# A change to a kernel

A Trainium2 kernel in Tile for eight cores. Each change is traced through the code before it is run; then its result is given, and at the end why.

## The reference

~~~python
import math
import jax, jax.numpy as jnp
from jax import lax
import numpy as np
D_MODEL = 1024
BATCH = 1
SEQ = 2048
DEPTH = 1
HEAD_DIM = 64
SB_HEADS = 8
SB_WIDTH = SB_HEADS * HEAD_DIM
DIFF_HEADS = 4
DIFF_QK_WIDTH = DIFF_HEADS * 2 * HEAD_DIM
DIFF_V_DIM = 2 * HEAD_DIM
DIFF_WIDTH = DIFF_HEADS * DIFF_V_DIM
BLOCK_Q = 128
NORM_EPS = 1e-6
SPLIT_SIZES = (SB_WIDTH, SB_WIDTH, SB_WIDTH, SB_WIDTH,
               DIFF_QK_WIDTH, DIFF_QK_WIDTH, DIFF_WIDTH, DIFF_WIDTH,
               D_MODEL, D_MODEL)
IN_COLS = sum(SPLIT_SIZES)
kernel_name = "stickbreak_diffattn_gated_hybrid"
def rms_norm(x, g):
    x32 = x.astype(jnp.float32)
    y = x32 * lax.rsqrt(jnp.mean(x32 * x32, axis=-1, keepdims=True) + NORM_EPS)
    return (y * g.astype(jnp.float32)).astype(x.dtype)
def split_cols(proj):
    parts, off = [], 0
    for n in SPLIT_SIZES:
        parts.append(proj[..., off:off + n])
        off += n
    return parts
def alibi_slopes(n_heads):
    return jnp.asarray(np.array([2.0 ** (-8.0 * (h + 1) / n_heads) for h in range(n_heads)], dtype=np.float32))
def to_blocks(t):
    B, S = t.shape[:2]
    t = t.reshape((B, S // BLOCK_Q, BLOCK_Q) + t.shape[2:])
    return jnp.moveaxis(t, 1, 0)
def from_blocks(t):
    t = jnp.moveaxis(t, 0, 1)
    return t.reshape((t.shape[0], t.shape[1] * t.shape[2]) + t.shape[3:])
def stick_breaking_attention(q, k, v):
    S, D = q.shape[1], q.shape[-1]
    scale = D ** -0.5
    kpos = jnp.arange(S)
    starts = jnp.arange(S // BLOCK_Q) * BLOCK_Q
    def block(args):
        q_blk, start = args
        z = jnp.einsum('bqhd,bkhd->bhqk', q_blk, k, preferred_element_type=jnp.float32) * scale
        qpos = start + jnp.arange(BLOCK_Q)
        mask = kpos[None, :] < qpos[:, None]
        neg_log_1m_beta = jnp.where(mask, jax.nn.softplus(z), 0.0)
        suffix = lax.cumsum(neg_log_1m_beta, axis=3, reverse=True) - neg_log_1m_beta
        log_a = jax.nn.log_sigmoid(z) - suffix
        a = jnp.where(mask, jnp.exp(log_a), 0.0)
        return jnp.einsum('bhqk,bkhd->bqhd', a.astype(v.dtype), v)
    out = lax.map(block, (to_blocks(q), starts))
    return from_blocks(out)
def differential_attention(q, k, v, slopes, lam):
    S, D = q.shape[1], q.shape[-1]
    scale = D ** -0.5
    kpos = jnp.arange(S)
    starts = jnp.arange(S // BLOCK_Q) * BLOCK_Q
    def block(args):
        q_blk, start = args
        s = jnp.einsum('bqhmd,bkhmd->bhmqk', q_blk, k, preferred_element_type=jnp.float32) * scale
        qpos = start + jnp.arange(BLOCK_Q)
        dist = (qpos[:, None] - kpos[None, :]).astype(jnp.float32)
        bias = -slopes[:, None, None, None] * dist
        s = jnp.where(dist >= 0, s + bias, -jnp.inf)
        p = jax.nn.softmax(s, axis=-1)
        attn = p[:, :, 0] - lam * p[:, :, 1]
        return jnp.einsum('bhqk,bkhe->bqhe', attn.astype(v.dtype), v)
    out = lax.map(block, (to_blocks(q), starts))
    return from_blocks(out)
def setup_float32(seed: int = 0) -> dict:
    key = jax.random.key(0)
    ks = jax.random.split(key, 14)
    f32 = jnp.float32
    nrm = lambda k, shape, s: jax.random.normal(k, shape, f32) * s
    return {
        "x": nrm(ks[0], (BATCH, SEQ, D_MODEL), 1.0),
        "pre_norm_g": 1.0 + nrm(ks[1], (DEPTH, D_MODEL), 0.02),
        "w_in": nrm(ks[2], (DEPTH, D_MODEL, IN_COLS), D_MODEL ** -0.5),
        "b_gate": nrm(ks[3], (DEPTH, 2 * D_MODEL), 0.02),
        "lambda_q1": nrm(ks[4], (DEPTH, HEAD_DIM), 0.1),
        "lambda_k1": nrm(ks[5], (DEPTH, HEAD_DIM), 0.1),
        "lambda_q2": nrm(ks[6], (DEPTH, HEAD_DIM), 0.1),
        "lambda_k2": nrm(ks[7], (DEPTH, HEAD_DIM), 0.1),
        "subln_g": 1.0 + nrm(ks[8], (DEPTH, DIFF_V_DIM), 0.02),
        "w_o_sb": nrm(ks[9], (DEPTH, SB_WIDTH, D_MODEL), SB_WIDTH ** -0.5),
        "w_o_diff": nrm(ks[10], (DEPTH, DIFF_WIDTH, D_MODEL), DIFF_WIDTH ** -0.5),
        "w_out": nrm(ks[11], (DEPTH, D_MODEL, D_MODEL), D_MODEL ** -0.5),
        "post_norm_g": 1.0 + nrm(ks[12], (DEPTH, D_MODEL), 0.02),
    }
def reference_float32(x, pre_norm_g, w_in, b_gate, lambda_q1, lambda_k1, lambda_q2, lambda_k2,
              subln_g, w_o_sb, w_o_diff, w_out, post_norm_g):
    B, S, _ = x.shape
    slopes = alibi_slopes(DIFF_HEADS)
    for layer in range(DEPTH):
        h = rms_norm(x, pre_norm_g[layer])
        proj = jnp.einsum('bsd,de->bse', h, w_in[layer])
        (sb_q, sb_k, sb_v, sb_z, df_q, df_k, df_v, df_z, g_sb, g_df) = split_cols(proj)
        sb_out = stick_breaking_attention(
            sb_q.reshape(B, S, SB_HEADS, HEAD_DIM),
            sb_k.reshape(B, S, SB_HEADS, HEAD_DIM),
            sb_v.reshape(B, S, SB_HEADS, HEAD_DIM)).reshape(B, S, SB_WIDTH)
        y_sb = jnp.einsum('bse,ed->bsd', sb_out * jax.nn.silu(sb_z), w_o_sb[layer])
        lambda_init = 0.8 - 0.6 * math.exp(-0.3 * layer)
        lam = (jnp.exp(jnp.sum(lambda_q1[layer] * lambda_k1[layer]).astype(jnp.float32))
               - jnp.exp(jnp.sum(lambda_q2[layer] * lambda_k2[layer]).astype(jnp.float32))
               + lambda_init)
        df_out = differential_attention(
            df_q.reshape(B, S, DIFF_HEADS, 2, HEAD_DIM),
            df_k.reshape(B, S, DIFF_HEADS, 2, HEAD_DIM),
            df_v.reshape(B, S, DIFF_HEADS, DIFF_V_DIM), slopes, lam)
        df_out = (rms_norm(df_out, subln_g[layer]) * (1.0 - lambda_init)).reshape(B, S, DIFF_WIDTH)
        y_df = jnp.einsum('bse,ed->bsd', df_out * jax.nn.silu(df_z), w_o_diff[layer])
        gates = jax.nn.sigmoid(jnp.concatenate([g_sb, g_df], axis=-1) + b_gate[layer])
        merged = gates[..., :D_MODEL] * y_sb + gates[..., D_MODEL:] * y_df
        out = jnp.einsum('bsd,de->bse', merged, w_out[layer])
        x = x + rms_norm(out, post_norm_g[layer])
    return x
_drawn_inputs = setup_float32
def setup_float32(seed=0):
    import zlib
    import numpy as np
    out = dict(_drawn_inputs(seed))
    spreads = {}
    factors = {'b_gate': 8.0,
     'lambda_k1': 3.14,
     'lambda_q2': 3.304,
     'subln_g': 4.951,
     'post_norm_g': 4.086}
    for name, (base, spread) in spreads.items():
        noise = np.random.default_rng([zlib.crc32(name.encode()), seed]).standard_normal(out[name].shape)
        drawn = base * np.exp(spread * noise) if base else spread * noise
        out[name] = __import__('jax').numpy.asarray(drawn.astype(out[name].dtype))
    for name, factor in factors.items():
        out[name] = (out[name] * factor).astype(out[name].dtype)
    return out
def setup_inputs():
    return {k: jnp.asarray(v).astype(jnp.bfloat16) for k, v in setup_float32(0).items()}
def reference(**inputs):
    out = reference_float32(**{k: v.astype(jnp.float32) for k, v in inputs.items()})
    return jax.tree.map(lambda v: v.astype(jnp.bfloat16), out)
~~~

## The kernel

This version passes the check below.

~~~python
import contextlib
import itertools
from types import SimpleNamespace
import numpy as np
import concourse.bass as bass
from concourse import mybir
from concourse.libnrt import PhysicalAddress
from concourse.replica_groups import get_dma_mask_from_physical, logical_to_physical_core_id
AF = mybir.ActivationFunctionType
ALU = mybir.AluOpType
AX = mybir.AxisListType
BF = mybir.dt.bfloat16
F16 = mybir.dt.float16
F32 = mybir.dt.float32
I32 = mybir.dt.int32
GROUPS = [list(range(8))]
NEG = -30000.0
EPS = 1e-6
SAFE_BITS = int(np.float32(48.0).view(np.int32))
def input_shard_spec():
    return {}
def _const_table():
    i = np.arange(128)
    l, j = i[:, None], i[None, :]
    eye = (l == j).astype(np.float32)
    tri = (l >= j).astype(np.float32)
    shift = (l == j - 1).astype(np.float32) - eye
    carry = ((l == 127) & (j == 0)).astype(np.float32)
    last = np.broadcast_to(l == 127, (128, 128)).astype(np.float32)
    m_sb = (l < j).astype(np.float32)
    m_inc = (l <= j).astype(np.float32)
    m_dr = np.where(j > l, NEG, 0.0)
    return np.concatenate([eye, tri, shift, carry, last, m_sb, m_inc, m_dr], 1).astype(np.float16)
def _aug_table():
    pos = np.arange(2048)
    lo, hi, one, zero = pos % 128, pos // 128 * 128, np.ones(2048), np.zeros(2048)
    per_core = []
    for core in range(8):
        s = 2.0 ** (-2.0 * (core // 2 + 1))
        k = np.stack([one, s * lo, s * hi, one, one])
        q = np.stack([zero, one, one, -s * lo, -s * hi])
        per_core.append(np.concatenate([k, q], 1))
    return np.stack(per_core).astype(np.float16)
def _chunks(blocks):
    pairs = [(b, kb) for b in blocks for kb in range(b, -1, -1)]
    return [pairs[i:i + 4] for i in range(0, len(pairs), 4)]
PIECES = {1: 2, 0: 4}
CH = {1: _chunks(range(8, 16)), 0: _chunks((7, 0, 6, 1, 5, 2, 4, 3))}
def kernel(tc, ins, outs):
    nc = tc.nc
    E = mybir.EngineType
    pid = nc.sync.partition_id()
    x, w_in = ins["x"], ins["w_in"]
    out = outs[0]
    ctab = nc.inline_tensor(_const_table())
    atab = nc.inline_tensor(_aug_table())
    es = contextlib.ExitStack()
    with es:
        cst = es.enter_context(tc.sbuf_pool(name="cst", bufs=1))
        wk = es.enter_context(tc.sbuf_pool(name="wk", bufs=2))
        rowp = tc.sbuf_pool(name="rowp", bufs=1)
        rp = rowp.__enter__()
        ct = cst.tile([128, 8, 128], F16, name="ct")
        nc.scalar.dma_start(out=ct[:, 0, :], in_=ctab[:, 0:128])
        eye, tri, shift, carry, last, m_sb, m_inc, m_dr = (ct[:, i, :] for i in range(8))
        pg = cst.tile([128, 8], BF, name="pg")
        nc.scalar.dma_start(out=pg[:], in_=ins["pre_norm_g"][0, :].rearrange("(d p) -> p d", p=128))
        sg = cst.tile([128, 128], BF, name="sg")
        nc.scalar.dma_start(out=sg[:], in_=ins["subln_g"][0:1, :].to_broadcast([128, 128]))
        lamv = cst.tile([128, 4, 64], BF, name="lamv")
        xin = cst.tile([128, 2, 1024], BF, name="xin")
        for h in range(2):
            nc.sync.dma_start(out=xin[:, h, :], in_=x[0, bass.ds(pid * 128 + h * 1024, 128), :])
        wz = [rp.tile([128, 8, 512], BF, name=f"wz{i}") for i in range(2)]
        wg = [cst.tile([128, 2, 8, 512], BF, name=f"wg{i}") for i in range(2)]
        wqk = cst.tile([128, 8, 256], BF, name="wqk")
        wv = cst.tile([128, 8, 128], BF, name="wv")
        w_r = w_in[0].rearrange("(d p) c -> p d c", p=128)
        for i, c0 in enumerate((1536, 3584)):
            nc.sync.dma_start(out=wz[i][:], in_=w_r[:, :, c0:c0 + 512])
        for i, c0 in enumerate((2048, 0, 2560, 512)):
            nc.sync.dma_start(out=wqk[:, :, i * 64:i * 64 + 64], in_=w_r[:, :, bass.ds(pid * 64 + c0, 64)])
        kT = cst.tile([128, 2048], F16, name="kT")
        qT = cst.tile([128, 2048], F16, name="qT")
        kS = cst.tile([128, 2048], F16, name="kS")
        qS = cst.tile([128, 2048], F16, name="qS")
        sqt = cst.tile([128, 4, 512], BF, name="sqt")
        own = cst.tile([128, 2, 8, 128], BF, name="own")
        hTs = [cst.tile([128, 8, 8, 128], BF, name=f"hT{h}") for h in range(2)]
        eyeb = cst.tile([128, 128], BF, name="eyeb")
        nc.vector.tensor_copy(eyeb[:], eye)
        epsc = cst.tile([128, 2], F32, name="epsc")
        nc.vector.memset(epsc[:, 0:1], EPS)
        nc.vector.memset(epsc[:, 1:2], 4 * EPS)
        pgf = cst.tile([128, 8], F32, name="pgf")
        zro = cst.tile([128, 8], F32, name="zro")
        nc.vector.memset(zro[:], 0.0)
        bd = cst.tile([128, 2, 128], BF, name="bd")
        vtx = cst.tile([128, 16, 64], BF, name="vtx")
        vrx = cst.tile([128, 16, 64], BF, name="vrx")
        vs = cst.tile([128, 16, 65], F16, name="vs")
        dv = cst.tile([128, 16, 65], F16, name="dv")
        va = cst.tile([128, 16, 129], BF, name="va")
        G = cst.tile([128, 16, 17], F32, name="G")
        gT = cst.tile([128, 16, 256], F16, name="gT")
        zs = cst.tile([128, 2, 512], BF, name="zs")
        zd = cst.tile([128, 2, 4, 128], BF, name="zd")
        lam = cst.tile([128, 4], F32, name="lam")
        bg = cst.tile([128, 16], BF, name="bg")
        bgf = cst.tile([128, 16], F32, name="bgf")
        png = cst.tile([128, 1024], BF, name="png")
        mx = cst.tile([128, 8], F32, name="mx")
        mxb = cst.tile([128, 1], BF, name="mxb")
        ssl = cst.tile([128, 1], F32, name="ssl")
        with tc.psum_pool(name="pp", bufs=1, reuse_waits="tile") as pp:
            turn = itertools.cycle(("uf", "ad"))
            pj = lambda: next(turn)
            ss = cst.tile([128, 2], F32, name="ss")
            rstd = cst.tile([128, 2], F32, name="rstd")
            nc.gpsimd.tensor_copy(pgf[:], pg[:])
            nc.gpsimd.memset(sqt[:], 0.0)
            for _ in range(9):
                wm = pp.tile([128, 512], F32, name="wm", tag="b", bufs=4)
                nc.tensor.matmul(wm[:], lhsT=sqt[:, 0, 0:128], rhs=sqt[:, 0, :], start=True, stop=True)
            for h in range(2):
                sq = rp.tile([128, 1024], BF, name="sq", bufs=2)
                if h == 0:
                    nc.scalar.activation(rstd[:, 0:1], epsc[:, 0:1], AF.Sqrt)
                    nc.scalar.activation(rstd[:, 1:2], rstd[:, 0:1], AF.Square)
                if h == 0:
                    nc.vector.scalar_tensor_tensor(out=sq[:], in0=xin[:, h, :], scalar=1.0, in1=xin[:, h, :], op0=ALU.mult, op1=ALU.mult, accum_out=ss[:, h:h + 1])
                else:
                    nc.scalar.activation(sq[:], xin[:, h, :], AF.Square, accum_out=ss[:, h:h + 1])
                nc.scalar.activation(rstd[:, h:h + 1], ss[:, h:h + 1], AF.Sqrt, scale=1.0 / 1024, bias=epsc[:, 0:1])
                nc.vector.reciprocal(rstd[:, h:h + 1], rstd[:, h:h + 1])
                hn = rp.tile([128, 1024], BF, name="hn", bufs=2)
                nc.vector.tensor_scalar(out=hn[:], in0=xin[:, h, :], scalar1=rstd[:, h:h + 1], scalar2=None, op0=ALU.mult)
                tp = pp.tile([128, 8, 128], BF, name="tp", tag=pj(), bufs=2)
                for d in range(8):
                    nc.tensor.transpose(tp[:, d, :], hn[:, d * 128:(d + 1) * 128], eyeb[:])
                nc.vector.tensor_tensor(out=own[:, h, 0:4], in0=tp[:, 0:4], in1=pg[:, 0:4].unsqueeze(2).to_broadcast([128, 4, 128]), op=ALU.mult)
                for d in range(4, 8):
                    nc.scalar.activation(own[:, h, d], tp[:, d], AF.Copy, scale=pgf[:, d:d + 1])
            with tc.collective(replica_groups=GROUPS, shared_outs=[t[:] for t in hTs], sems=4) as cc:
                parts = [(h, slice(d, d + 4)) for h in range(2) for d in (0, 4)]
                incs = [cc.remote_dma_broadcast_einops(hTs[h][:, :, ds], own[:, h, ds], remote_sem=sem, repeat="R p d f -> S p R d f") for (h, ds), sem in zip(parts, cc.sems)]
                for (h, ds), sem, inc in zip(parts, cc.sems, incs):
                    cc.wait_inc(sem, inc, acquire=[hTs[h][:, :, ds]])
            nc.vector.tensor_copy(wv[0:1, 0, 0:1], own[0:1, 1, 0, 0:1])
            nc.sync.dma_start(out=wv[:, :, 0:64], in_=w_r[:, :, bass.ds(pid * 64 + 1024, 64)])
            nc.sync.dma_start(out=wv[:, :, 64:128], in_=w_r[:, :, bass.ds(pid * 64 + 3072, 64)])
            nc.sync.dma_start(out=ct[:, 1:8], in_=ctab[:, 128:1024].rearrange("p (a b) -> p a b", a=7))
            aug = atab[bass.ds(pid, 1), :, :].rearrange("a r c -> (a r) c")
            nc.sync.dma_start(out=kT[64:69, :], in_=aug[:, 0:2048])
            nc.sync.dma_start(out=qT[64:69, :], in_=aug[:, 2048:4096])
            nc.sync.dma_start(out=bg[:], in_=ins["b_gate"][0, :].rearrange("(c p) -> p c", p=128))
            for i, n in enumerate(("lambda_q1", "lambda_k1", "lambda_q2", "lambda_k2")):
                nc.sync.dma_start(out=lamv[:, i, :], in_=ins[n][0:1, :].to_broadcast([128, 64]))
            nc.sync.dma_start(out=png[:], in_=ins["post_norm_g"][0:1, :].to_broadcast([128, 1024]))
            nc.gpsimd.memset(va[:, :, 128:129], 1.0)
            nc.gpsimd.memset(G[:], 1.0)
            nc.gpsimd.memset(vs[:, :, 64:65], 0.0)
            nc.gpsimd.tensor_copy(dv[:, :, 64:65], ct[:, 0, 0:1].unsqueeze(1).to_broadcast([128, 16, 1]))
            nc.gpsimd.memset(bd[:], 0.0)
            nc.gpsimd.memset(bd[0:64, 0, 0:64], 8.0)
            nc.gpsimd.memset(bd[64:128, 0, 64:128], 0.125)
            nc.gpsimd.memset(bd[:, 1, :], 1.0 / 128)
            def zproj(h, i):
                zp = pp.tile([128, 512], F32, name="zp", tag=pj(), bufs=2)
                for d in range(8):
                    nc.tensor.matmul(zp[:], lhsT=own[:, h, d, :], rhs=wz[i][:, d, :], start=d == 0, stop=d == 7)
                th = wk.tile([128, 512], F32, name="th", bufs=1)
                nc.scalar.activation(th[:], zp[:], AF.Tanh, scale=0.5)
                if i == 0:
                    nc.vector.scalar_tensor_tensor(out=zs[:, h], in0=th[:], scalar=1.0, in1=zp[:], op0=ALU.add, op1=ALU.mult)
                else:
                    nc.vector.scalar_tensor_tensor(out=th[:], in0=th[:], scalar=1.0, in1=zp[:], op0=ALU.add, op1=ALU.mult)
                    nc.vector.scalar_tensor_tensor(out=zd[:, h], in0=th[:].rearrange("p (a b) -> p a b", a=4), scalar=0.4, in1=sg[:].unsqueeze(1).to_broadcast([128, 4, 128]), op0=ALU.mult, op1=ALU.mult)
            for i in range(2):
                for h in range(2):
                    zproj(h, i)
            rowp.__exit__(None, None, None)
            spp = es.enter_context(tc.sbuf_pool(name="spp", bufs=1, reuse_waits="tile"))
            sps = {h: spp.tile([128, sum(len(c) for c in CH[h]) * 128], F16, name=f"sp{h}") for h in range(2)}
            def proj(t):
                hT, s0 = hTs[t // 2], 4 * (t % 2)
                sl = slice(t * 512, t * 512 + 512)
                pss = {}
                def mm(m, ds):
                    if m not in pss:
                        pss[m] = pp.tile([128, 4, 128], F32, name="ps", tag=pj(), bufs=2)
                    ps = pss[m]
                    for d in ds:
                        nc.tensor.matmul(ps[:], lhsT=wqk[:, d, m * 128:m * 128 + 128], rhs=hT[:, s0:s0 + 4, d, :], start=d == 0, stop=d == 7)
                def qk(m, dst, dstS, ds=range(8)):
                    mm(m, ds)
                    psf = pss[m][:].rearrange("p a b -> p (a b)")
                    sc = 0.125 if m == 0 else 1.0
                    nc.vector.tensor_scalar(out=dst[0:64, sl], in0=psf[0:64], scalar1=sc, scalar2=None, op0=ALU.mult)
                    if t < 2:
                        for r in (64, 0):
                            nc.scalar.activation(dstS[r:r + 64, sl], psf[64:128], AF.Copy, scale=sc)
                    else:
                        nc.vector.tensor_scalar(out=dstS[64:128, sl], in0=psf[64:128], scalar1=sc, scalar2=None, op0=ALU.mult)
                        nc.gpsimd.tensor_copy(dstS[0:64, sl], dstS[64:128, sl])
                    r0 = 64 * m
                    nc.vector.tensor_tensor(out=sqt[r0:r0 + 64, t, :], in0=dst[0:64, sl], in1=dst[0:64, sl], op=ALU.mult)
                def v():
                    pv = pp.tile([128, 4, 128], F32, name="pv", tag=pj(), bufs=2)
                    for i in range(4):
                        for d in range(8):
                            nc.tensor.matmul(pv[:, i, :], lhsT=hT[:, s0 + i, d, :], rhs=wv[:, d, :], start=d == 0, stop=d == 7)
                    b = slice(4 * t, 4 * t + 4)
                    nc.vector.tensor_scalar(out=vs[:, b, 0:64], in0=pv[:, :, 0:64], scalar1=0.5, scalar2=None, op0=ALU.mult)
                    nc.vector.tensor_copy(vtx[:, b, :], pv[:, :, 64:128])
                def diff():
                    pd = pp.tile([128, 4, 64], F32, name="pd", tag=pj(), bufs=2)
                    for i in range(4):
                        b = 4 * t + i
                        nc.tensor.matmul(pd[:, i, :], lhsT=shift, rhs=vs[:, b, 0:64], start=True, stop=b == 0)
                        if b:
                            nc.tensor.matmul(pd[:, i, :], lhsT=carry, rhs=vs[:, b - 1, 0:64], start=False, stop=True)
                    nc.vector.tensor_copy(dv[:, 4 * t:4 * t + 4, 0:64], pd[:])
                def bound():
                    sqs = sqt[:, t, :]
                    pb = pp.tile([128, 512], F32, name="pb", tag=pj(), bufs=2)
                    nc.tensor.matmul(pb[:], lhsT=bd[:, 0, :], rhs=sqs, start=True, stop=True)
                    nc.vector.reduce_max(mx[:, t:t + 1], pb[:], axis=AX.X)
                return [lambda **a: qk(0, qT, qS, **a), lambda **a: qk(1, kT, kS, **a), v, diff, bound, mm]
            def zbatch(cs):
                zz = [pp.tile([128, 4, 128], F32, name="z", tag="b", bufs=4) for _ in cs]
                for c in range(0, len(cs), 2):
                    for i in range(4):
                        for r, (h, ch), z in zip((0, 64), cs[c:c + 2], zz[c:c + 2]):
                            if i < len(CH[h][ch]):
                                b, kb = CH[h][ch][i]
                                nc.tensor.matmul(z[:, i, :], lhsT=kS[r:r + 64, kb * 128:kb * 128 + 128], rhs=qS[r:r + 64, b * 128:b * 128 + 128], start=True, stop=True)
                for (h, ch), z in zip(cs, zz):
                    pairs = CH[h][ch]
                    n = len(pairs)
                    nc.scalar.activation(sps[h][:, ch * 512:ch * 512 + n * 128].rearrange("p (a b) -> p a b", b=128), z[:, 0:n, :], AF.Softplus)
                    for i, (b, kb) in enumerate(pairs):
                        if b == kb:
                            blk = sps[h][:, ch * 512 + i * 128:ch * 512 + i * 128 + 128]
                            nc.gpsimd.tensor_tensor(out=blk, in0=blk, in1=m_sb, op=ALU.mult)
            pr = [proj(t) for t in range(4)]
            zc = [(h, c) for h in range(2) for c in range(len(CH[h]))]
            zb = [lambda cs=zc[i:i + 4]: zbatch(cs) for i in range(0, len(zc), 4)]
            rcv = [{lo: cst.tile([128, 8, w], F16, name=f"rcv{h}{lo}") for lo, w in ((0, 64), (64, 128))} for h in range(2)]
            block = tc.collective(replica_groups=GROUPS, shared_outs=[vrx[:]] + [rcv[1][lo][:] for lo in (0, 64)], sems=3)
            cc1 = block.__enter__()
            for t in wg:
                nc.gpsimd.tensor_copy(t[0:1, 0:2, 0, 0:1], hTs[1][0:1, 0, 0:2, 0:1])
            for i in range(4):
                nc.sync.dma_start(out=wg[i // 2][:, i % 2], in_=w_r[:, :, 4096 + 512 * i:4608 + 512 * i])
            nc.gpsimd.tensor_scalar(out=bgf[:], in0=bg[:], scalar1=0.5, scalar2=None, op0=ALU.mult)
            (q0, k0, v0, d0, b0, m0), (q1, k1, v1, d1, b1, m1), (q2, k2, v2, d2, b2, _), (q3, k3, v3, d3, b3, _) = pr
            gps = []
            def early_gate(c):
                gp = pp.tile([128, 2, 128], F32, name="gpe", tag="ad", bufs=2)
                for d in range(8):
                    nc.tensor.matmul(gp[:], lhsT=wg[0][:, 0, d, c * 128:c * 128 + 128], rhs=own[:, :, d, :], start=d == 0, stop=d == 7)
                gps.append(gp)
            order = [lambda m=m, i=i: m(i, range(4)) for m in (m0, m1) for i in range(2)]
            order += [lambda f=f: f(ds=range(4, 8)) for f in (q0, k0, q1, k1)]
            def risk_bound():
                nc.vector.reduce_max(mx[:, 4:5], mx[:, 0:4], axis=AX.X)
                nc.vector.tensor_copy(mxb[:], mx[:, 4:5])
                pf = pp.tile([128, 1], F32, name="pf", tag="uf", bufs=2)
                nc.tensor.matmul(pf[:], lhsT=bd[:, 1, :], rhs=mxb[:], start=True, stop=True)
                nc.vector.tensor_copy(mx[:, 5:6], pf[:])
            z = zb
            order += [q2, z[0], k2, z[1], q3, z[2], k3, z[3], v0, b0, z[4], v1, b1, d0, z[5], v3, b2, d1, z[6], v2, b3, z[7], d2, d3,
                      lambda: early_gate(0), z[8], risk_bound, lambda: early_gate(1)]
            with tc.manual_schedule(engines={E.PE, E.Activation, E.DVE}):
                for f in order:
                    f()
            wo = hTs[0][:].rearrange("p a b c -> p (a b c)").rearrange("p (m k d) -> p m k d", m=2, k=4)
            wout = hTs[1][:].rearrange("p a b c -> p (a b c)").rearrange("p (k d) -> p k d", k=8)
            nc.sync.dma_start(out=wo[:, 0], in_=ins["w_o_sb"][0].rearrange("(k p) d -> p k d", p=128))
            nc.sync.dma_start(out=wo[:, 1], in_=ins["w_o_diff"][0].rearrange("(k p) d -> p k d", p=128))
            lp = wk.tile([128, 2, 64], F32, name="lp", bufs=1)
            nc.gpsimd.tensor_tensor(out=lp[:, 0, :], in0=lamv[:, 0, :], in1=lamv[:, 1, :], op=ALU.mult)
            nc.gpsimd.tensor_tensor(out=lp[:, 1, :], in0=lamv[:, 2, :], in1=lamv[:, 3, :], op=ALU.mult)
            for arm in tc.SwitchCoreId([E.Pool], n=128):
                rank, base = arm.logical % 8, arm.logical - arm.logical % 8
                me, peer = (logical_to_physical_core_id(base + r, arm.node_id_4) for r in (rank, rank ^ 1))
                dst = PhysicalAddress.from_phys(peer, node_id=arm.node_id_4)
                cc1.remote_dma(vrx[:], vtx[:], remote_sem=cc1.sems[2], pid=dst.pnc, routing_id=dst.rid, dma_engine_mask=get_dma_mask_from_physical(me, peer))
                cc1.wait_inc(cc1.sems[2], bin(get_dma_mask_from_physical(peer, me)).count("1"), acquire=[vrx[:]])
            nc.gpsimd.tensor_copy(va[:, :, 0:64], vtx[:])
            nc.gpsimd.tensor_copy(va[:, :, 64:128], vrx[:])
            nc.gpsimd.tensor_copy(wout[0:1, 0, 0:1], vrx[0:1, 0, 0:1])
            nc.sync.dma_start(out=wout[:], in_=ins["w_out"][0].rearrange("(k p) d -> p k d", p=128))
            risk = nc.values_load(mx[0:1, 5:6].bitcast(I32), min_val=0, max_val=2 ** 31 - 1)
            with tc.If(risk > SAFE_BITS):
                nm = spp.tile([128, 65], F16, name="nm")
                nc.vector.memset(nm[:], 0.0)
                mrow = spp.tile([128, 4], F32, name="mrow")
                for b in range(16):
                    nk = (b + 1) * 128
                    cs = list(range(0, nk, 512))
                    for c in cs:
                        n = min(512, nk - c)
                        ms = pp.tile([128, 512], F32, name="ms", tag="b", bufs=4)
                        nc.tensor.matmul(ms[:, 0:n], lhsT=qT[0:69, b * 128:b * 128 + 128], rhs=kT[0:69, c:c + n], start=True, stop=c != cs[-1])
                        if c == cs[-1]:
                            nc.tensor.matmul(ms[:, n - 128:n], lhsT=eye, rhs=m_dr, start=False, stop=True)
                        nc.vector.reduce_max(mrow[:, c // 512:c // 512 + 1], ms[:, 0:n], axis=AX.X)
                    nc.vector.reduce_max(nm[:, 64:65], mrow[:, 0:len(cs)], axis=AX.X)
                    pm = pp.tile([128, 128], F32, name="pm", tag="b", bufs=4)
                    nc.tensor.matmul(pm[0:65, :], lhsT=nm[:], rhs=eye, start=True, stop=True)
                    nc.vector.tensor_scalar(out=qT[64:65, b * 128:b * 128 + 128], in0=pm[64:65, :], scalar1=-1.0, scalar2=None, op0=ALU.mult)
            pe = pp
            snd = [{lo: src[:, lo * 8:lo * 8 + 8 * w].rearrange("p (a b) -> p a b", a=8) for lo, w in ((0, 64), (64, 128))} for src in (kS, qS)]
            accs = {}
            ads = {}
            def gate(c):
                t = {}
                def mm():
                    t[0] = pe.tile([128, 2, 128], F32, name="gp", tag="uf", bufs=2)
                    for d in range(8):
                        nc.tensor.matmul(t[0][:], lhsT=wg[c // 8][:, (c // 4) % 2, d, (c % 4) * 128:(c % 4) * 128 + 128], rhs=own[:, :, d, :], start=d == 0, stop=d == 7)
                def evac():
                    nc.scalar.activation(gT[:, c, :].rearrange("p (a b) -> p a b", a=2), t[0][:], AF.Tanh, scale=0.5, bias=bgf[:, c:c + 1])
                return mm, evac
            def sb_job(h, c):
                pairs = CH[h][c]
                n = len(pairs)
                d = {}
                def fill():
                    C = pe.tile([128, 4, 128], F32, name="C", tag="b", bufs=4)
                    nc.tensor.matmul(C[:, 0:n, :], lhsT=tri, rhs=sps[h][:, c * 512:c * 512 + n * 128], start=True, stop=True)
                    d["C"] = C
                def act():
                    P = wk.tile([128, 4, 128], F16, name="P", bufs=4)
                    nc.scalar.activation(P[:, 0:n, :], d["C"][:, 0:n, :], AF.Exp, scale=-1.0)
                    d["P"] = P
                def av():
                    for lo in range(0, n, 4):
                        part(lo, min(n, lo + 4))
                def part(lo, hi):
                    U = pe.tile([128, 4, 128], F32, name="U", tag="uf", bufs=2)
                    for i in range(lo, hi):
                        b, kb = pairs[i]
                        nc.tensor.matmul(U[:, i - lo, 0:65], lhsT=d["P"][:, i, :], rhs=dv[:, kb, :], start=True, stop=b != kb)
                        if b == kb:
                            nc.tensor.matmul(U[:, i - lo, 0:65], lhsT=last, rhs=vs[:, b, :], start=False, stop=True)
                    i = lo
                    while i < hi:
                        b, kb = pairs[i]
                        m = min(hi - i, kb + 1)
                        g0, u = b - kb, i - lo
                        Tm = wk.tile([128, 4, 64], F32, name="Tm", bufs=6)
                        if kb > 0:
                            nc.vector.tensor_tensor_scan(out=G[:, b, g0 + 1:g0 + 1 + m], data0=U[:, u:u + m, 64], data1=zro[:, 0:m], initial=G[:, b, g0:g0 + 1] if g0 else 1.0, op0=ALU.mult, op1=ALU.add)
                        nc.vector.tensor_tensor(out=Tm[:, 0:m, :], in0=U[:, u:u + m, 0:64], in1=G[:, b, g0:g0 + m].unsqueeze(2).to_broadcast([128, m, 64]), op=ALU.mult)
                        w = m
                        while w > 1:
                            k = w // 2
                            nc.gpsimd.tensor_tensor(out=Tm[:, 0:k, :], in0=Tm[:, 0:k, :], in1=Tm[:, w - k:w, :], op=ALU.add)
                            w -= k
                        res = Tm[:, 0, :]
                        done = kb + 1 == m
                        if b in accs:
                            nc.gpsimd.tensor_tensor(out=snd[h][0][:, b % 8, :] if done else res, in0=res, in1=accs[b], op=ALU.add)
                        elif done:
                            nc.gpsimd.tensor_copy(snd[h][0][:, b % 8, :], res)
                        accs[b] = res
                        i += m
                return fill, act, av
            def df_job(h, c):
                pairs = CH[h][c]
                n = len(pairs)
                d = {}
                def fill():
                    S = pe.tile([128, 4, 128], F32, name="S", tag="b", bufs=4)
                    for i, (b, kb) in enumerate(pairs):
                        nc.tensor.matmul(S[:, i, :], lhsT=kT[0:69, kb * 128:kb * 128 + 128], rhs=qT[0:69, b * 128:b * 128 + 128], start=True, stop=True)
                    d["S"] = S
                def act():
                    p = wk.tile([128, 4, 128], BF, name="p", bufs=4)
                    nc.scalar.activation(p[:, 0:n, :], d["S"][:, 0:n, :], AF.Exp)
                    for i, (b, kb) in enumerate(pairs):
                        if b == kb:
                            nc.vector.scalar_tensor_tensor(out=p[:, i, :], in0=p[:, i, :], scalar=1e38, in1=m_inc, op0=ALU.min, op1=ALU.mult)
                    d["p"] = p
                def av():
                    for i, (b, kb) in enumerate(pairs):
                        if b == kb:
                            ads[b] = pe.tile([128, 129], F32, name="ad", tag="ad", bufs=2)
                        ad = ads[b][:]
                        nc.tensor.matmul(ad, lhsT=d["p"][:, i, :], rhs=va[:, kb, :], start=b == kb, stop=kb == 0)
                        if kb == 0:
                            rl = wk.tile([128, 1], F32, name="rl", bufs=4)
                            nc.vector.reciprocal(rl[:], ad[:, 128:129])
                            ads['rl'] = rl[:]
                            nc.vector.tensor_scalar(out=snd[h][64][:, b % 8, :], in0=ad[:, 0:128], scalar1=rl[:], scalar2=None, op0=ALU.mult)
                return fill, act, av
            def exchange(cc, h):
                los = (0, 64)
                incs = [cc.remote_dma_broadcast_einops(rcv[h][lo][:], snd[h][lo], remote_sem=cc.sems[i], rearrange="R p S f -> S p R f") for i, lo in enumerate(los)]
                for i, lo in enumerate(los):
                    cc.wait_inc(cc.sems[i], incs[i], acquire=[rcv[h][lo][:]])
            al = [t.rearrange("p (r d) -> p r d", r=8) for t in (sps[1][:, 4096:12288].bitcast(BF), wg[0][:].rearrange("p a b c -> p (a b c)"))]
            def gather(cc, sems, h, fin):
                n = 1024 // PIECES[h]
                pieces = [slice(c, c + n) for c in range(0, 1024, n)]
                for arm in tc.SwitchCoreId([E.Pool], n=128):
                    rank, base = arm.logical % 8, arm.logical - arm.logical % 8
                    ph = [logical_to_physical_core_id(base + r, arm.node_id_4) for r in range(8)]
                    if rank:
                        dst = PhysicalAddress.from_phys(ph[0], node_id=arm.node_id_4)
                        m = get_dma_mask_from_physical(ph[rank], ph[0])
                        for cs, sem in zip(pieces, sems):
                            cc.remote_dma(al[h][:, rank, cs], fin[:, cs], remote_sem=sem, pid=dst.pnc, routing_id=dst.rid, dma_engine_mask=m)
                    else:
                        cc.wait_entry_barrier(synchronizes=[al[h]])
                        tot = sum(bin(get_dma_mask_from_physical(ph[r], ph[0])).count("1") for r in range(1, 8))
                        for cs, sem in zip(pieces, sems):
                            cc.wait_inc(sem, tot, acquire=[al[h][:, 1:8, cs]])
                if h == 0:
                    for ab in range(2):
                        for c in range(2):
                            rows, cols = slice(c * 64, c * 64 + 64), slice(ab * 512, ab * 512 + 512)
                            nc.sync.dma_start(out=out[0, ab * 64:ab * 64 + 64, c * 512:c * 512 + 512], in_=fin[rows, cols])
                    for i, cs in enumerate(pieces):
                        for c, eng in ((0, nc.sync), (1, nc.scalar)):
                            d0 = c * 512 + i % 2 * 256
                            eng.dma_start(out=out[0, 128:1024, d0:d0 + 256].rearrange("(r a p) d -> a p r d", r=7, a=2)[i // 2], in_=al[0][c * 64:c * 64 + 64, 1:8, cs])
                    return
                nc.sync.dma_start(out=out[0, h * 1024:h * 1024 + 128, :], in_=fin[:])
                for cs in pieces:
                    nc.sync.dma_start(out=out[0, h * 1024 + 128:h * 1024 + 1024, cs].rearrange("(r p) d -> p r d", p=128), in_=al[h][:, 1:8, cs])
            png2 = sps[1][:, 12288:12800].bitcast(BF)
            x2 = sps[0][:, 0:1024].bitcast(BF)
            def final(h):
                ys = {}
                oT = {}
                d = {}
                def pre_sb():
                    osb = wk.tile([128, 8, 64], BF, name="osb")
                    nc.vector.tensor_tensor(out=osb[:], in0=rcv[h][0][:], in1=zs[:, h].rearrange("p (a b) -> p a b", a=8), op=ALU.mult)
                    d[0] = osb[:].rearrange("p a b -> p (a b)")
                def pre_df(newton):
                    eng = nc.gpsimd if newton else nc.vector
                    pair = rcv[h][64][:].rearrange("p (a m) f -> p a m f", m=2)
                    dd = spp.tile([128, 4, 128], F32, name="dd", bufs=1)
                    dz = wk.tile([128, 512], F32, name="th", bufs=1)[:].rearrange("p (a b) -> p a b", a=4)
                    s4 = wk.tile([128, 2, 4], F32, name="s4")
                    r4 = wk.tile([128, 4], F32, name="r4")
                    odf = wk.tile([128, 4, 128], BF, name="odf")
                    d['r4'] = r4[:, 0:1]
                    d[1] = odf[:].rearrange("p a b -> p (a b)")
                    def sub(c):
                        nc.vector.scalar_tensor_tensor(out=dd[:, :, c:c + 64], in0=pair[:, :, 1, 64 - c:128 - c], scalar=lam[:, 3:4], in1=pair[:, :, 0, c:c + 64], op0=ALU.mult, op1=ALU.add)
                    def sqr(a):
                        d2 = wk.tile([128, 128], F32, name="d2", bufs=2)
                        if newton or a < 2:
                            nc.vector.scalar_tensor_tensor(out=d2[:], in0=dd[:, a], scalar=1.0, in1=dd[:, a], op0=ALU.mult, op1=ALU.mult, accum_out=s4[:, 0, a:a + 1])
                        else:
                            nc.scalar.activation(d2[:], dd[:, a], AF.Square, accum_out=s4[:, 0, a:a + 1])
                    def times_z():
                        eng.tensor_tensor(out=dz, in0=dd[:], in1=zd[:, h], op=ALU.mult)
                    def scale():
                        eng.tensor_tensor(out=odf[:], in0=dz, in1=r4[:].unsqueeze(2).to_broadcast([128, 4, 128]), op=ALU.mult)
                    if not newton:
                        def root():
                            nc.scalar.activation(s4[:, 1], s4[:, 0], AF.Sqrt, scale=1.0 / 128, bias=epsc[:, 0:1])
                            nc.vector.reciprocal(r4[:], s4[:, 1])
                        return [lambda: sub(0), lambda: sub(64), lambda: sqr(2), lambda: sqr(3), lambda: sqr(0), lambda: sqr(1), times_z, root, scale]
                    v, y = s4[:, 1], r4[:]
                    t = wk.tile([128, 4], F32, name="nt")
                    steps = [lambda: nc.vector.tensor_scalar(out=v, in0=s4[:, 0], scalar1=1.0 / 128, scalar2=EPS, op0=ALU.mult, op1=ALU.add),
                             lambda: nc.vector.tensor_scalar(out=y.bitcast(I32), in0=v.bitcast(I32), scalar1=-0.5, scalar2=float(0x5f3759df), op0=ALU.mult, op1=ALU.add)]
                    for _ in range(2):
                        steps += [lambda: nc.vector.tensor_tensor(out=t[:], in0=y, in1=y, op=ALU.mult),
                                  lambda: nc.vector.scalar_tensor_tensor(out=t[:], in0=t[:], scalar=-0.5, in1=v, op0=ALU.mult, op1=ALU.mult),
                                  lambda: nc.vector.scalar_tensor_tensor(out=y, in0=t[:], scalar=1.5, in1=y, op0=ALU.add, op1=ALU.mult)]
                    return [lambda: sub(0), lambda: sub(64)] + [lambda a=a: sqr(a) for a in range(4)] + [steps[0], times_z] + steps[1:] + [scale]
                def tr(m):
                    tp = pe.tile([128, 4, 128], BF, name="tp2", tag="uf" if h else next(ytag), bufs=2)
                    for a in range(4):
                        nc.tensor.transpose(tp[:, a, :], d[m][:, a * 128:a * 128 + 128], eyeb[:])
                    oT[m] = wk.tile([128, 4, 128], BF, name="oT", bufs=3)
                    nc.vector.tensor_copy(oT[m][:], tp[:])
                def y(m, q):
                    if q == 0:
                        ys[m] = spp.tile([128, 8, 128], BF, name="yg", bufs=2)
                    yp = pe.tile([128, 4, 128], F32, name="y", tag=next(ytag), bufs=2)
                    for i in range(4):
                        dcol = (4 * q + i) * 128
                        for a in range(4):
                            nc.tensor.matmul(yp[:, i, :], lhsT=wo[:, m, a, dcol:dcol + 128], rhs=oT[m][:, a, :], start=a == 0, stop=a == 3)
                    c0 = 8 * m + 4 * q
                    nc.vector.scalar_tensor_tensor(out=ys[m][:, 4 * q:4 * q + 4], in0=gT[:, c0:c0 + 4, h * 128:h * 128 + 128], scalar=1.0, in1=yp[:], op0=ALU.add, op1=ALU.mult)
                def merge(q):
                    q4 = slice(4 * q, 4 * q + 4)
                    nc.vector.tensor_tensor(out=ys[0][:, q4], in0=ys[0][:, q4], in1=ys[1][:, q4], op=ALU.add)
                ssq = wk.tile([128, 8], F32, name="ssq")
                pos, fo = [], sps[1][:, h * 2048:h * 2048 + 2048].bitcast(F32)
                CS = (slice(0, 512), slice(512, 768), slice(768, 1024))
                def po(c):
                    n = CS[c].stop - CS[c].start
                    p = pe.tile([128, 512], F32, name="po", tag="b", bufs=4)[:, 0:n]
                    for k in range(8):
                        nc.tensor.matmul(p, lhsT=ys[0][:, k, :], rhs=wout[:, k, CS[c]], start=k == 0, stop=k == 7)
                    sqo = spp.tile([128, 512], BF, name="sqo")
                    nc.scalar.activation(sqo[:, 0:n], p, AF.Square, accum_out=ssq[:, c:c + 1])
                    if c < 2:
                        nc.vector.tensor_scalar(out=ssq[:, 4 + c:5 + c], in0=ssq[:, c:c + 1], scalar1=1.0 / 1024, scalar2=ssq[:, 4:5] if c else 4 * EPS, op0=ALU.mult, op1=ALU.add)
                    pos.append(p)
                def aside(c):
                    cs = CS[c]
                    nc.scalar.activation(fo[:, cs], pos[c], AF.Copy)
                    nc.gpsimd.tensor_tensor(out=fo[:, cs], in0=fo[:, cs], in1=png[:, cs], op=ALU.mult)
                def scale_aside():
                    fc = spp.tile([128, 1024], BF, name="fin", bufs=2)
                    for c in range(2):
                        cs = slice(c * 512, c * 512 + 512)
                        nc.scalar.activation(fo[:, cs], fo[:, cs], AF.Copy, scale=ssq[:, 3:4])
                        nc.gpsimd.tensor_tensor(out=fc[:, cs], in0=fo[:, cs], in1=xin[:, h, cs], op=ALU.add)
                    return fc
                def rst():
                    nc.scalar.activation(ssq[:, 6:7], ssq[:, 2:3], AF.Sqrt, scale=1.0 / 1024, bias=ssq[:, 5:6])
                    nc.vector.reciprocal(ssq[:, 3:4], ssq[:, 6:7])
                def po_half(ab, fc):
                    cols = slice(ab * 512, ab * 512 + 512)
                    p = pe.tile([128, 512], F32, name="po", tag="b", bufs=4)
                    for k in range(8):
                        for c in range(2):
                            nc.tensor.matmul(p[c * 64:c * 64 + 64, :], lhsT=ys[0][:, k, ab * 64:ab * 64 + 64], rhs=wout[:, k, c * 512:c * 512 + 512], start=k == 0, stop=k == 7)
                    sqo = spp.tile([128, 512], BF, name="sqo")
                    nc.scalar.activation(sqo[:], p[:], AF.Square, accum_out=ssq[:, ab:ab + 1])
                    for r in (0, 64):
                        nc.vector.tensor_scalar(out=ssq[r:r + 64, 2 + ab:3 + ab], in0=ssq[64 - r:128 - r, ab:ab + 1], scalar1=1.0 / 1024, scalar2=4 * EPS, op0=ALU.mult, op1=ALU.add)
                    nc.scalar.activation(ssq[:, 4 + ab:5 + ab], ssq[:, ab:ab + 1], AF.Sqrt, scale=1.0 / 1024, bias=ssq[:, 2 + ab:3 + ab])
                    nc.vector.tensor_tensor(out=fo[:, cols], in0=p[:], in1=png2, op=ALU.mult)
                    nc.vector.reciprocal(ssq[:, 6 + ab:7 + ab], ssq[:, 4 + ab:5 + ab])
                    for c0 in (0, 256):
                        cs = slice(ab * 512 + c0, ab * 512 + c0 + 256)
                        nc.vector.scalar_tensor_tensor(out=fc[:, cs], in0=fo[:, cs], scalar=ssq[:, 6 + ab:7 + ab], in1=x2[:, cs], op0=ALU.mult, op1=ALU.add)
                return SimpleNamespace(d=d, pre_sb=pre_sb, pre_df=pre_df, tr=tr, y=y, merge=merge, po=po, rst=rst, po_half=po_half, aside=aside, scale_aside=scale_aside)
            def units(h, lead):
                sb = [sb_job(h, c) for c in range(len(CH[h]))]
                df = [df_job(h, c) for c in range(len(CH[h]))]
                o = []
                for i in range(len(sb) + lead):
                    if i < len(sb):
                        o.append(sb[i])
                    if i >= lead:
                        o.append(df[i - lead])
                return o
            def run(jobs, extra):
                for j in jobs[:3]:
                    j[0]()
                jobs[0][1]()
                for i, (f, a, v) in enumerate(jobs):
                    if i + 3 < len(jobs):
                        jobs[i + 3][0]()
                    if i + 1 < len(jobs):
                        jobs[i + 1][1]()
                    for g in extra.get(i, ()):
                        g()
                    v()
            ytag = itertools.cycle(("ad", "uf"))
            fs = {h: final(h) for h in range(2)}
            f, g = fs[1], fs[0]
            with tc.manual_schedule(engines={E.PE, E.Activation, E.DVE}):
                def gates(ids, step):
                    fill = {}
                    for n, i in enumerate(ids):
                        mm, evac = gate(i)
                        fill.setdefault(step * n, []).append(mm)
                        fill.setdefault(step * n + 1, []).append(evac)
                    return fill
                fill = gates(range(2, 9), 7)
                for c, gp in enumerate(gps):
                    fill.setdefault(c, []).insert(0, lambda c=c, gp=gp: nc.scalar.activation(gT[:, c, :].rearrange("p (a b) -> p a b", a=2), gp[:], AF.Tanh, scale=0.5, bias=bgf[:, c:c + 1]))
                run(units(1, 1), fill)
                exchange(cc1, 1)
                block.__exit__(None, None, None)
                for i in range(2):
                    nc.vector.reduce_sum(lam[:, i:i + 1], lp[:, i, :], axis=AX.X)
                nc.scalar.activation(lam[:, 0:2], lam[:, 0:2], AF.Exp)
                nc.vector.tensor_tensor(out=lam[:, 2:3], in0=lam[:, 1:2], in1=lam[:, 0:1], op=ALU.subtract)
                nc.vector.tensor_scalar(out=lam[:, 3:4], in0=lam[:, 2:3], scalar1=-0.2, scalar2=None, op0=ALU.add)
                fill = {}
                for u, i in zip((0, 3, 6, 9, 12, 14, 16), range(9, 16)):
                    mm, evac = gate(i)
                    fill.setdefault(u, []).append(mm)
                    fill.setdefault(u + 1, []).append(evac)
                fill.setdefault(3, []).append(f.pre_sb)
                fill.setdefault(9, []).append(lambda: f.tr(0))
                steps = f.pre_df(True)
                for i in range(len(steps)):
                    fill.setdefault(4 + i * 9 // len(steps), []).append(steps[i])
                fill.setdefault(16, []).append(lambda: f.tr(1))
                run(units(0, 2), fill)
            for c in range(2):
                nc.sync.dma_start(out=png2[c * 64:c * 64 + 64, :], in_=ins["post_norm_g"][0:1, c * 512:c * 512 + 512].to_broadcast([64, 512]))
                for ab in range(2):
                    nc.sync.dma_start(out=x2[c * 64:c * 64 + 64, ab * 512:ab * 512 + 512], in_=x[0, bass.ds(pid * 128 + ab * 64, 64), c * 512:c * 512 + 512])
            with tc.manual_schedule(engines={E.PE, E.Activation, E.DVE, E.Pool}):
                with tc.collective(replica_groups=GROUPS, shared_outs=[rcv[0][lo][:] for lo in (0, 64)] + al, sems=8) as cc:
                    exchange(cc, 0)
                    nc.scalar.activation(ssl[:], ads['rl'], AF.Sqrt)
                    f.y(0, 0)
                    f.y(0, 1)
                    for q in range(2):
                        f.y(1, q)
                        f.merge(q)
                    g.pre_sb()
                    steps = g.pre_df(False)
                    for w in steps[:-2]:
                        w()
                    f.po(0)
                    f.aside(0)
                    g.tr(0)
                    for w in steps[-2:]:
                        w()
                    f.po(1)
                    f.po(2)
                    f.rst()
                    f.aside(1)
                    f.aside(2)
                    fin = f.scale_aside()
                    g.y(0, 0)
                    g.tr(1)
                    g.y(0, 1)
                    for q in range(2):
                        g.y(1, q)
                        g.merge(q)
                    gather(cc, cc.sems[2:4], 1, fin)
                    fin0 = spp.tile([128, 1024], BF, name="fin", bufs=2)
                    for ab in range(2):
                        g.po_half(ab, fin0)
                    gather(cc, cc.sems[4:8], 0, fin0)
~~~

## The check

Each version is built for the chip and then run in the instruction-level simulator with its race detector on. The run must end, and the outputs must be finite and agree with the reference within bounds. A version can fail by a data race, a semaphore race, a deadlock, NaN or inf, wrong values, a read of memory that it has not written, or a refusal by the build. The simulator fills memory that was never written with NaN and refuses most reads of bytes that still belong to an earlier tile. Tile gives a tile its slot at its first write; tiles of one tag take their slots in the order in which the code first writes them, while other ready work may be reordered; a deadlock over slots is found when the kernel is built.

## Change 1, to the kernel above

~~~diff
--- before.py
+++ after.py
@@ -44,7 +44,7 @@
 def _chunks(blocks):
     pairs = [(b, kb) for b in blocks for kb in range(b, -1, -1)]
     return [pairs[i:i + 4] for i in range(0, len(pairs), 4)]
-PIECES = {1: 2, 0: 4}
+PIECES = {1: 4, 0: 4}
 CH = {1: _chunks(range(8, 16)), 0: _chunks((7, 0, 6, 1, 5, 2, 4, 3))}
 def kernel(tc, ins, outs):
     nc = tc.nc
@@ -429,8 +429,10 @@
                             d0 = c * 512 + i % 2 * 256
                             eng.dma_start(out=out[0, 128:1024, d0:d0 + 256].rearrange("(r a p) d -> a p r d", r=7, a=2)[i // 2], in_=al[0][c * 64:c * 64 + 64, 1:8, cs])
                     return
-                nc.sync.dma_start(out=out[0, h * 1024:h * 1024 + 128, :], in_=fin[:])
-                for cs in pieces:
+                for i, cs in enumerate(pieces):
+                    if i % 2 == 0:
+                        half = slice(i * 256, i * 256 + 512)
+                        nc.sync.dma_start(out=out[0, h * 1024:h * 1024 + 128, half], in_=fin[:, half])
                     nc.sync.dma_start(out=out[0, h * 1024 + 128:h * 1024 + 1024, cs].rearrange("(r p) d -> p r d", p=128), in_=al[h][:, 1:8, cs])
             png2 = sps[1][:, 12288:12800].bitcast(BF)
             x2 = sps[0][:, 0:1024].bitcast(BF)
@@ -516,9 +518,11 @@
                     nc.gpsimd.tensor_tensor(out=fo[:, cs], in0=fo[:, cs], in1=png[:, cs], op=ALU.mult)
                 def scale_aside():
                     fc = spp.tile([128, 1024], BF, name="fin", bufs=2)
-                    for c in range(2):
-                        cs = slice(c * 512, c * 512 + 512)
-                        nc.scalar.activation(fo[:, cs], fo[:, cs], AF.Copy, scale=ssq[:, 3:4])
+                    nc.scalar.activation(fo[:, 0:512], fo[:, 0:512], AF.Copy, scale=ssq[:, 3:4])
+                    for c in (1, 2):
+                        nc.vector.scalar_tensor_tensor(out=fo[:, CS[c]], in0=pos[c], scalar=ssq[:, 3:4], in1=png[:, CS[c]], op0=ALU.mult, op1=ALU.mult)
+                    for c in range(0, 1024, 256):
+                        cs = slice(c, c + 256)
                         nc.gpsimd.tensor_tensor(out=fc[:, cs], in0=fo[:, cs], in1=xin[:, h, cs], op=ALU.add)
                     return fc
                 def rst():
@@ -622,8 +626,6 @@
                     f.po(1)
                     f.po(2)
                     f.rst()
-                    f.aside(1)
-                    f.aside(2)
                     fin = f.scale_aside()
                     g.y(0, 0)
                     g.tr(1)
~~~

### Trace

1. Hunks in the diff's order.
 - `PIECES = {1: 4, 0: 4}`: the h=1 gather is cut into four column pieces instead of two. Touches `pieces`, `al[1]`, `fin` and the semaphores given to that gather.
 - `gather`, h=1 tail: `fin` is stored in two halves of 512 columns, interleaved with four piece stores from `al[1]`.
 - `scale_aside`: columns 0:512 of `fo` are still scaled on ScalarE; `CS[1]` and `CS[2]` come directly from PSUM (`pos[1]`, `pos[2]`, tag "b") through VectorE with `png`; the adds on Pool become four of 256 columns.
 - The calls `f.aside(1)` and `f.aside(2)` are removed.

2. PSUM lifetime of `pos[1]`, `pos[2]`. The po tiles of tag "b" (4 slots) are three for f, then two from `po_half`. The last reader of `pos[1]` and `pos[2]` was `aside`; now it is `scale_aside`, called straight after `f.rst()`. Can a later first write of tag "b" starve? Between them only `g.y` and `g.tr` take PSUM tiles, with tags "ad" and "uf". `g.po_half` comes after the new readers in code order, and all four engines here are manually ordered. Five po tiles over four slots therefore drain in order with no cycle.

3. Legality of the new VectorE operation. `out=fo[:, CS[c]]` is fp32 in SBUF, `in0=pos[c]` is PSUM fp32, `in1=png` is SBUF bf16, and `ssq[:, 3:4]` is a pointer scalar in SBUF. That is one PSUM tensor input, the number the Trainium skill allows a VectorE instruction. Shapes: `CS[1]` and `CS[2]` are 256 wide, and `p` is sliced `[:, 0:n]` with n=256. All operands start at partition 0. They fit.

4. Who writes each input first? `ssq[:, 3:4]` is written by the reciprocal in `rst`, before `scale_aside`. `png` was loaded early by DMA. `fo[:, 0:512]` was written by `aside(0)`: a ScalarE copy, then a Pool multiply by `png`. The ScalarE rescale follows it across engines, with a tracked dependency. `fo[:, 512:1024]` is now first written by the new VectorE operations, which include both factors `ssq` and `png`, exactly once each. The arithmetic equals the former scale × value × `png`.

5. `fo` storage: for h=1, `sps[1][:, 2048:4096]` viewed as 1024 fp32. `al[0]` starts at `sps[1]` column 4096, so there is no overlap. The h=1 softplus entries there are last read by the fills of `run(units(1, 1), fill)`, long before.

6. The four Pool adds: c = 0, 256, 512, 768 cover 0:1024 of `fc` without gap; each reads `xin[:, 1, cs]`. The first two need the ScalarE result, the third `CS[1]`, the fourth `CS[2]`. `fin` is complete before `gather` uses it.

7. Local store of `fin`. i=0: half = 0:512. i=2: half = 512:1024. i=1 and 3 skip. All 1024 columns go to rows 1024:1152 once.

8. The split itself. `n = 1024 // 4 = 256`, so `pieces` = 0:256, 256:512, 512:768, 768:1024. The call is unchanged: `gather(cc, cc.sems[2:4], 1, fin)`, which passes two semaphores. Does the send loop cover four pieces? It reads `for cs, sem in zip(pieces, sems)`, and zip stops at the shorter list. Trip 1: 0:256 with sems[2]. Trip 2: 256:512 with sems[3]. There is no trip 3. Every rank 1 to 7 sends only columns 0:512. In the earlier version n was 512, so two semaphores covered 1024 columns.

9. The receiving side of rank 0: `for cs, sem in zip(pieces, sems): cc.wait_inc(sem, tot, acquire=...)` also has two trips, each expecting `tot` increments, which the two sends of each rank supply. So nothing hangs and the counts match; each semaphore has one wait. Does the second gather reuse these? It takes `cc.sems[4:8]`, four semaphores for four pieces, which is full coverage.

10. The store loop is not zipped: `for i, cs in enumerate(pieces)` has four trips. i=2 stores `al[1][:, 1:8, 512:768]` to rows 1152:2048, and i=3 stores 768:1024. No remote write reaches those bytes. What is there? `al[1]` is `wg[0][:]` flattened to `(r d)`, with 8 × 1024 bf16 elements per partition, exactly `[2, 8, 512]`. It was filled by `nc.sync.dma_start(out=wg[i // 2][:, i % 2], ...)` for i = 0 and 1 with gate columns of `w_in`. So these are initialised, finite weights of a tile that is still owned.

11. Could that read be a race or a refused read instead? Nobody writes the unsent bytes after the weight load; gate matmuls only read them. No conflicting access remains, and the memory is not NaN. Could the collective demand that all of a shared output be acquired? The printed acquire is `al[h][:, 1:8, cs]`, which never covers row block 0 of `al` even in the passing version, so full coverage is not required by what is printed. A finer check on unacquired bytes cannot be read from these lines.

12. Size of the error. On the output core, rows 1152:2048, columns 512:1024, hold bf16 entries of `w_in` (spread about 1/32), where x plus a normalised term with gain about 4 belongs. That is 896 × 512 outputs of 2048 × 1024, far outside any sensible bound.

13. Weighing: the rewritten `scale_aside` closes at steps 2 to 6. The fault is the truncated zip in step 8, certain on every schedule; it leaves semaphores balanced, memory written and values finite. The forecast is wrong values. A lesser possibility is that the tool objects to reading a shared output that was not acquired.

Verdict before the run: it gives wrong values (chance of passing: 3 in 100).

### Result

The version gave wrong values.

~~~text
AssertionError: relative error 4.671320e-01 > 2e-2
assert 0.46713203198743286 < 0.02
~~~

## Trying a fix

Step 8 found it: 896 × 512 of 2048 × 1024 outputs are wrong, a share of 0.219 whose square root, 0.468, fits the relative error 0.467 against 2e-2. The repair must supply four semaphores for the four pieces, without taking any from `cc.sems[4:8]`'s user.

~~~diff
--- before.py
+++ after.py
@@ -607,5 +607,5 @@
                     nc.sync.dma_start(out=x2[c * 64:c * 64 + 64, ab * 512:ab * 512 + 512], in_=x[0, bass.ds(pid * 128 + ab * 64, 64), c * 512:c * 512 + 512])
             with tc.manual_schedule(engines={E.PE, E.Activation, E.DVE, E.Pool}):
-                with tc.collective(replica_groups=GROUPS, shared_outs=[rcv[0][lo][:] for lo in (0, 64)] + al, sems=8) as cc:
+                with tc.collective(replica_groups=GROUPS, shared_outs=[rcv[0][lo][:] for lo in (0, 64)] + al, sems=10) as cc:
                     exchange(cc, 0)
                     nc.scalar.activation(ssl[:], ads['rl'], AF.Sqrt)
@@ -634,7 +634,7 @@
                         g.y(1, q)
                         g.merge(q)
-                    gather(cc, cc.sems[2:4], 1, fin)
+                    gather(cc, cc.sems[2:6], 1, fin)
                     fin0 = spp.tile([128, 1024], BF, name="fin", bufs=2)
                     for ab in range(2):
                         g.po_half(ab, fin0)
-                    gather(cc, cc.sems[4:8], 0, fin0)
+                    gather(cc, cc.sems[6:10], 0, fin0)
~~~

Both zips of the h=1 gather now make four trips, so all 1024 columns are sent and acquired, and the h=0 gather keeps four semaphores of its own: 2 + 4 + 4 = 10. The new risk is a limit on the semaphores of one collective, since no printed block asks for more than 8. A second fault in `scale_aside` could also have hidden behind the first, but its operands and coverage check out, and the error size leaves little room for one. Chance of passing: 86 in 100.

The patched version passed the check.

The pass confirms that a collective with ten semaphores builds and that four pieces on four semaphores give right values; the patched version was not run on a chip. The patch cures the fault, adds no order beyond one wait per piece, and gives up two more semaphores. Setting `PIECES[1]` back to 2 alone would send every column, but it would not repair the kernel: the changed store loop would run only for i = 0 and 1, so columns 512:1024 of rank 0's own `fin` would never reach rows 1024:1152. The `scale_aside` and `fin` hunks were not tested alone.

## Why change 1 failed

The deciding rule is Python's `zip` in the code: it ends with its shorter argument, so a gather sends and awaits no more pieces than it is given semaphores. Before the change `PIECES[1]` was 2 and `cc.sems[2:4]` held two, so the lists had equal length. A chip would store the same weights, so it is harmed too (not run).

The trace in hindsight. Steps 8 and 10 decided it, and both hold: the zip run trip by trip, then the unzipped store loop followed to the gate weights. Step 12 describes the missing term only roughly and needed no more. The result settles the doubt left in steps 11 and 13: the tool did not object to reading shared-output bytes that no acquire covered. The patched version keeps the `scale_aside` rewrite and the split `fin` store, and its pass agrees with what steps 2 to 7 say of them.

To carry over. When a constant sets how many pieces a transfer is cut into, count the semaphores passed at each call: a `zip` of pieces and semaphores silently drops the surplus pieces, while an unzipped store loop still writes them out.
